# A change to a kernel

A Trainium2 kernel in Tile. Each change is traced through the code before it is run; then its result is given, and at the end why.

## The inputs

From the reference program:

~~~python
D_MODEL = 1024
BATCH = 1
SEQ = 256
DEPTH = 2
CHUNK = 64
LEFT_CHUNKS = 8
BAND = (LEFT_CHUNKS + 1) * CHUNK
HEAD_DIM = 64
N_HEADS_A = 8
N_HEADS_C = 8
WIDTH_A = N_HEADS_A * HEAD_DIM
WIDTH_C = N_HEADS_C * HEAD_DIM
POOL_WINDOWS = (2, 4, 8, 16)
N_POOL_GROUPS = 4
POOL_GROUP_DIM = 128
WIDTH_B = N_POOL_GROUPS * POOL_GROUP_DIM
REL_CLIP = 128
N_REL = 2 * REL_CLIP + 1
N_BRANCHES = 3
D_FF = 2816
Q_BLOCK = 128
N_MOD = 9
EPS = 1e-6
NEG_INF = -1e30
SPLIT_SIZES = (WIDTH_A, WIDTH_A, WIDTH_A, WIDTH_B, WIDTH_C, WIDTH_C, WIDTH_C, N_HEADS_C, N_BRANCHES * D_MODEL)
D_IN = sum(SPLIT_SIZES)
SPLIT_POINTS = tuple(int(p) for p in np.cumsum(SPLIT_SIZES)[:-1])
HEADS_PER_GROUP = 8
DILATION_GROUPS = ((128, 1), (512, 4), (2048, 16))
N_GROUPS = len(DILATION_GROUPS)
N_ATTN_HEADS = N_GROUPS * HEADS_PER_GROUP
QKV_WIDTH = N_ATTN_HEADS * HEAD_DIM
ATTN_OUT = HEADS_PER_GROUP * HEAD_DIM
CONV_WIDTH = D_MODEL
CONV_K = 3
NUM_BUCKETS = 32
MAX_DISTANCE = 2048
BLOCK = 128
def setup_inputs(seed=0):
    out = dict(first_inputs(seed))
    for name, value in second_inputs(seed + 1).items():
        if name != "x":
            out[name + "_2"] = value
    return out
def setup_inputs(seed=0):
    import zlib
    import numpy as np
    out = dict(_drawn_inputs(seed))
    spreads = {}
    factors = {'qk_gain': 7.405, 'pool_scale': 3.37}
    for name, (base, spread) in spreads.items():
        noise = np.random.default_rng([zlib.crc32(name.encode()), seed]).standard_normal(out[name].shape)
        drawn = base * np.exp(spread * noise) if base else spread * noise
        out[name] = __import__('jax').numpy.asarray(drawn.astype(out[name].dtype))
    for name, factor in factors.items():
        out[name] = (out[name] * factor).astype(out[name].dtype)
    return out
~~~

## The kernel

This version passes the check below.

~~~python
from contextlib import ExitStack
import numpy as np
import concourse.bass as bass
import concourse.tile as tile
from concourse import mybir
F32 = mybir.dt.float32
F32R = mybir.dt.float32r
I32 = mybir.dt.int32
AF = mybir.ActivationFunctionType
OP = mybir.AluOpType
AX = mybir.AxisListType
P = 128
D = 1024
KT = D // P
DFF = 2816
W1 = 6664
W2 = 9728
NH = 8
HD = 64
EPS = 1e-6
BIG = 1e30
NEG = -1e30
HL = 10
LAG = 7
RAW = 3
NS = 33
SLOT = 520
MM = 5
TP = 3
GE = 2
GK = 8
class Program:
    def __init__(self, tc, ctx, ins, out):
        self.tc, self.nc, self.i, self.out = tc, tc.nc, ins, out
        pool = lambda name, bufs, **kw: ctx.enter_context(tc.tile_pool(name=name, bufs=bufs, **kw))
        self.const = pool("const", 1)
        self.rawp = pool("raw", RAW)
        self.hlp = pool("hl", HL)
        self.slots = pool("slots", NS)
        self.modp = pool("mods", 1)
        self.adap = pool("ada", 2)
        self.smallp = pool("small", 40)
        self.mmp = pool("mm", MM, space=bass.MemoryType.PSUM)
        self.tpp = pool("tp", TP, space=bass.MemoryType.PSUM)
        self.dram = pool("dram", 1, space=bass.MemoryType.DRAM)
        self.n = 0
        self.units = {}
        self.pos = [0, 0]
        self.mods = {}
        self.zi = 0
        self.guard = None
    def name(self, s):
        self.n += 1
        return f"{s}{self.n}"
    def S(self, shape, dt=F32):
        t = self.slots.tile([P, SLOT], dt, tag="s", name=self.name("s"))
        n = int(np.prod(shape))
        ap = t[:, :n]
        if len(shape) == 2:
            ap = ap.rearrange("p (a b) -> p a b", a=shape[0])
        elif len(shape) == 3:
            ap = ap.rearrange("p (a b c) -> p a b c", a=shape[0], b=shape[1])
        return ap
    def small(self, n, dt=F32):
        t = self.smallp.tile([P, 8], dt, tag="m", name=self.name("m"))
        return t[:, :n]
    def mm(self):
        return self.mmp.tile([P, 512], F32, tag="mm", name=self.name("mm"))
    def tp(self):
        return self.tpp.tile([P, 512], F32, tag="tp", name=self.name("tp"))
    def behind(self, ins):
        if self.guard and self.guard[1] <= self.pos[0] < self.guard[2]:
            self.tc.add_manual_dep(ins.ins, self.guard[0].name, mybir.DependencyInfo(
                mybir.DependencyClass.NoSync, mybir.DependencyReason.DATA), reason="behind")
    def half(self, t, spec, a):
        nc = self.nc
        key = self.pos[t]
        self.pos[t] += 1
        if t == 0:
            w, off, ld, k0, nk, c0, n = spec
            if a == 0:
                raw = self.rawp.tile([P, 4 * SLOT], F32, tag="raw", name=self.name("raw"))
                raw = raw[:, :nk * n].rearrange("p (k n) -> p k n", k=nk)
                src = self.i[w]
                nc.sync.dma_start(raw, bass.AP(tensor=src.tensor, offset=src.offset + off + k0 * P * ld + c0,
                                               ap=[[ld, P], [P * ld, nk], [1, n]]))
                self.raw = raw
            h = nk // 2
            sl = self.raw[:, a * h:(a + 1) * h, :]
            hi = self.hlp.tile([P, 2 * SLOT], F32R, tag="hi", name=self.name("hi"))
            lo = self.hlp.tile([P, 2 * SLOT], F32R, tag="lo", name=self.name("lo"))
            hi = hi[:, :h * n].rearrange("p (k n) -> p k n", k=h)
            lo = lo[:, :h * n].rearrange("p (k n) -> p k n", k=h)
            for r in range(h) if n > 256 else range(0, h, 2):
                rs = [slice(r, r + 1)] if n > 256 else [slice(r, r + 2)]
                if n > SLOT:
                    rs = [(slice(r, r + 1), slice(c, c + 512)) for c in range(0, n, 512)]
                for q in rs:
                    q = (slice(None),) + (q if isinstance(q, tuple) else (q,))
                    nc.scalar.copy(hi[q], sl[q])
                    self.behind(nc.vector.tensor_sub(lo[q], sl[q], hi.bitcast(F32)[q]))
            self.units[key] = (spec, a, hi, lo)
        got = self.units[key]
        assert got[0] == spec and got[1] == a
        if t == 1:
            del self.units[key]
        return got[2], got[3]
    def mm3(self, ps, x, wh, wl, start, stop):
        xh, xl = x
        mm = self.nc.tensor.matmul
        mm(ps, xh, wh, start=start, stop=False)
        mm(ps, xh, wl, start=False, stop=False)
        mm(ps, xl, wh, start=False, stop=stop)
    def gemm(self, t, xT, specs, ps, k0=0, nk=None):
        total = sum(s[4] for s in specs)
        done = 0
        for spec in specs:
            n = spec[6]
            for a in range(2):
                yield
                hi, lo = self.half(t, spec, a)
                for r in range(spec[4] // 2):
                    self.mm3(ps[:, :n], xT[done], hi[:, r, :], lo[:, r, :], done == 0, done == total - 1)
                    done += 1
    def gemm_wide(self, t, xT, w, off, ps2, kts, nk):
        for k in kts:
            spec = (w, off, D, k, 2, 0, D)
            for a in range(2):
                yield
                hi, lo = self.half(t, spec, a)
                for j in range(2):
                    c = slice(j * 512, (j + 1) * 512)
                    self.mm3(ps2[j], xT[k + a], hi[:, 0, c], lo[:, 0, c], k + a == 0, k + a == nk - 1)
    @staticmethod
    def cols(w, off, ld, c0, n, nk=KT):
        if n <= 256:
            return [(w, off, ld, k, 8, c0, n) for k in range(0, nk, 8)]
        return [(w, off, ld, k, 4, c0, n) for k in range(0, nk, 4)]
    def transposes(self, srcs):
        p = self.tp()
        for j, s in enumerate(srcs):
            self.nc.tensor.transpose(p[:, j * P:(j + 1) * P], s, self.ident)
        return p[:, :len(srcs) * P].rearrange("p (a b) -> p a b", b=P)
    def hilo(self, src):
        a = src.shape[1]
        hi = self.S([a, P], F32R)
        lo = self.S([a, P], F32R)
        self.nc.scalar.copy(hi, src)
        self.nc.vector.tensor_sub(lo, src, hi.bitcast(F32))
        return [(hi[:, j, :], lo[:, j, :]) for j in range(a)]
    def hilo_T(self, src):
        m = src.shape[1]
        return self.hilo(self.transposes([src[:, j:j + P] for j in range(0, m, P)]))
    def rsqrt(self, ss, n, inv):
        v = self.nc.vector
        ms, y, mh, a = (self.small(n) for _ in range(4))
        v.tensor_scalar(ms, ss, inv, EPS, op0=OP.mult, op1=OP.add)
        v.tensor_scalar(y.bitcast(I32), ms.bitcast(I32), -0.5, float(0x5F3759DF), op0=OP.mult, op1=OP.add)
        v.tensor_scalar(mh, ms, -0.5, None, op0=OP.mult)
        for _ in range(3):
            if n == 1:
                v.tensor_scalar(a, y, mh, y, op0=OP.mult, op1=OP.mult)
            else:
                v.tensor_mul(a, y, y)
                v.tensor_mul(a, a, mh)
            v.scalar_tensor_tensor(y, a, 1.5, y, op0=OP.add, op1=OP.mult)
        return y
    def rstd_x(self, t):
        nc, x = self.nc, self.x[t]
        scr = self.S([512])
        ss = self.small(2)
        for j in range(2):
            nc.scalar.activation(scr, x[:, j * 512:(j + 1) * 512], AF.Square, accum_out=ss[:, j:j + 1])
        s = self.small(1)
        nc.vector.tensor_add(s, ss[:, 0:1], ss[:, 1:2])
        return self.rsqrt(s, 1, 1.0 / D)
    def norm(self, t, A, B):
        nc, x = self.nc, self.x[t]
        r = self.rstd_x(t)
        out = []
        for j in range(2):
            c = slice(j * 512, (j + 1) * 512)
            h = self.S([512])
            nc.vector.scalar_tensor_tensor(h, x[:, c], r, A[:, c], op0=OP.mult, op1=OP.mult)
            last = nc.vector.tensor_add(h, h, B[:, c])
            out += self.hilo_T(h)
        self.guard = (last.ins, self.pos[0] + GE, self.pos[0] + GE + GK)
        return out
    def residual(self, t, ps2, G):
        nc, x = self.nc, self.x[t]
        for j in range(2):
            c = slice(j * 512, (j + 1) * 512)
            d = self.S([512])
            nc.vector.tensor_mul(d, ps2[j], G[:, c])
            nc.vector.tensor_add(x[:, c], x[:, c], d)
    def ada(self, blk, l, v, j):
        nc = self.nc
        w, b, ca = (("w_ada", "b_ada", self.ca[0]), ("ada_w_2", "ada_b_2", self.ca[1]))[blk]
        w, b = self.i[w], self.i[b]
        ld = 9 * D
        c0 = v * D + j * 512
        z = self.z[self.zi % 2]
        self.zi += 1
        nc.gpsimd.dma_start(z[0:1, :], bass.AP(tensor=b.tensor, offset=b.offset + l * ld + c0, ap=[[ld, 1], [1, 512]]))
        part = self.adap.tile([P, 512], F32, tag="part", name=self.name("part"))
        for u in range(2):
            raw = self.rawp.tile([P, 4 * SLOT], F32, tag="raw", name=self.name("raw"))
            raw = raw[:, :2048].rearrange("p (k n) -> p k n", k=4)
            nc.sync.dma_start(raw, bass.AP(tensor=w.tensor, offset=w.offset + (l * D + u * 512) * ld + c0,
                                           ap=[[ld, P], [P * ld, 4], [1, 512]]))
            for k in range(4):
                kt = u * 4 + k
                self.behind(nc.vector.scalar_tensor_tensor(part, raw[:, k, :], ca[:, kt:kt + 1],
                                                           part if kt else z, op0=OP.mult, op1=OP.add))
        hi = self.S([512], F32R)
        lo = self.S([512], F32R)
        nc.scalar.copy(hi, part)
        nc.vector.tensor_sub(lo, part, hi.bitcast(F32))
        ps = self.tp()
        nc.tensor.matmul(ps, self.ones, hi, start=True, stop=False)
        nc.tensor.matmul(ps, self.ones, lo, start=False, stop=True)
        return ps
    def mod(self, sub, what, j):
        nc = self.nc
        blk, l, s = sub
        if j == 0:
            self.mods[sub, what] = self.modp.tile([P, D], F32, tag=what, name=self.name(what))
        dst = self.mods[sub, what][:, j * 512:(j + 1) * 512]
        ps = self.ada(blk, l, 3 * s + {"B": 0, "A": 1, "G": 2}[what], j)
        if what == "A":
            g = self.i[("norm_gain", "norm_g_2")[blk]]
            gb = self.S([512])
            nc.gpsimd.dma_start(gb, bass.AP(tensor=g.tensor, offset=g.offset + (l * 3 + s) * D + j * 512,
                                            ap=[[0, P], [1, 512]]))
            nc.vector.scalar_tensor_tensor(dst, ps, 1.0, gb, op0=OP.add, op1=OP.mult)
        else:
            nc.scalar.mul(dst, ps, 0.5 if what == "G" else 1.0)
    def ffn(self, t, sub):
        nc = self.nc
        blk, l, s = sub
        f = 0 if s == 0 else 1
        sfx = ("", "_2")[blk]
        m = self.mods
        hT = self.norm(t, m[sub, "A"], m[sub, "B"])
        g = []
        gT = {}
        def prep(i):
            n = min(512, DFF - i * 512)
            gT[i] = self.hilo_T(g[i][:, :n])
        off = (l * 2 + f) * D * DFF
        for j in range(6):
            n = min(512, DFF - j * 512)
            pg = self.mm()
            yield from self.gemm(t, hT, self.cols("ffn_w_gate" + sfx, off, DFF, j * 512, n), pg)
            gj = self.S([512])
            nc.scalar.activation(gj[:, :n], pg[:, :n], AF.Silu)
            pu = self.mm()
            yield from self.gemm(t, hT, self.cols("ffn_w_up" + sfx, off, DFF, j * 512, n), pu)
            nc.vector.tensor_mul(gj[:, :n], gj[:, :n], pu[:, :n])
            g.append(gj)
            if j == 4:
                prep(0)
        del hT
        o = [self.mm(), self.mm()]
        off = (l * 2 + f) * DFF * D
        xT = {}
        for i in range(6):
            for kk, pair in enumerate(gT.pop(i)):
                xT[i * 4 + kk] = pair
            if i + 1 < 6:
                prep(i + 1)
            nk = min(4, 22 - i * 4)
            yield from self.gemm_wide(t, xT, "ffn_w_down" + sfx, off, o, range(i * 4, i * 4 + nk, 2), 22)
        self.residual(t, o, m[sub, "G"])
    def heads_T(self, src, scale):
        p = self.transposes([src[:, j * P:(j + 1) * P] for j in range(4)])
        o = self.S([4, P])
        self.nc.scalar.mul(o, p, scale)
        return o
    def head_norm_T(self, ps, gain):
        nc = self.nc
        sq = self.S([512])
        nc.scalar.activation(sq, ps, AF.Square)
        ss = self.small(NH)
        nc.vector.tensor_reduce(ss, sq.rearrange("p (h e) -> p h e", h=NH), axis=AX.X, op=OP.add)
        r = self.rsqrt(ss, NH, 1.0 / HD)
        n = self.S([512])
        nc.vector.tensor_mul(n.rearrange("p (h e) -> p h e", h=NH), ps.rearrange("p (h e) -> p h e", h=NH),
                             r[:, :, None].to_broadcast([P, NH, HD]))
        return self.heads_T(n, gain)
    def head(self, x, h):
        return x[(h % 2) * HD:(h % 2 + 1) * HD, h // 2, :]
    def weigh(self, t, pv, ssum):
        nc = self.nc
        r = self.small(NH)
        nc.vector.reciprocal(r, ssum)
        o = self.S([512])
        nc.vector.tensor_mul(o.rearrange("p (h e) -> p h e", h=NH), pv.rearrange("p (h e) -> p h e", h=NH),
                             r[:, :, None].to_broadcast([P, NH, HD]))
        return self.hilo_T(o)
    def attend(self, t, qT, kT, V, extra, bias):
        nc = self.nc
        nk = t + 1
        g = 4 // nk
        pv = self.tp()
        ssum = self.small(NH)
        nmin = self.small(NH)
        for h0 in [a + b for a in range(0, NH, 2 * g) for b in range(2)]:
            heads = range(h0, h0 + 2 * g, 2)
            ps = self.tp()[:].rearrange("p (h k c) -> p h k c", h=g, k=nk)
            more = extra(h0, g, ps) if extra else []
            for i, (out, lhs, rhs) in enumerate(more):
                nc.tensor.matmul(out, lhs, rhs, start=i == 0, stop=False, skip_group_check=True)
            for hh, h in enumerate(heads):
                for k in range(nk):
                    nc.tensor.matmul(ps[:, hh, k, :], self.head(qT, h), self.head(kT[k], h),
                                     start=not more, stop=True, skip_group_check=True)
            e = self.S([g, nk * P])
            for hh, h in enumerate(heads):
                nc.vector.tensor_tensor_reduce(e[:, hh, :].rearrange("p (k c) -> p k c", k=nk), ps[:, hh], bias(h),
                                               scale=1.0, scalar=BIG, op0=OP.add, op1=OP.min,
                                               accum_out=nmin[:, h:h + 1])
                nc.scalar.activation(e[:, hh, :], e[:, hh, :], AF.Exp, bias=nmin[:, h:h + 1], scale=-1.0,
                                     accum_out=ssum[:, h:h + 1])
            p = self.transposes([e[:, hh, k * P:(k + 1) * P] for hh in range(g) for k in range(nk)])
            pT = self.S([4, P])
            nc.vector.tensor_copy(pT, p)
            for hh, h in enumerate(heads):
                for k in range(nk):
                    nc.tensor.matmul(pv[:, h * HD:(h + 1) * HD], pT[:, hh * nk + k, :],
                                     V[k][:, h * HD:(h + 1) * HD], start=k == 0, stop=k == nk - 1,
                                     skip_group_check=True)
        return self.weigh(t, pv, ssum)
    def toeplitz(self, tab, row0, rows, off, n, nrow, dst):
        self.nc.gpsimd.dma_start(dst, bass.AP(tensor=tab.tensor, offset=tab.offset + row0 * 384 + off,
                                              ap=[[tab.shape[1] - 1, P], [rows * 384, nrow], [1, n]]))
    def evac(self, ps, n=512):
        o = self.S([n])
        self.nc.scalar.copy(o, ps[:, :n])
        return o
    def gate(self, ps):
        e = self.S([512])
        self.nc.scalar.activation(e, ps, AF.Tanh, scale=0.5)
        return e
    def mixer1(self, t, sub):
        nc = self.nc
        _, l, s = sub
        m, sh = self.mods, self.shared
        off = l * D * W1
        hT = self.norm(t, m[sub, "A"], m[sub, "B"])
        cols = lambda c0, n=512: self.cols("w_in", off, W1, c0, n)
        if t == 0:
            sh.clear()
            qg = self.small(4)
            for a in range(2):
                src = self.i["qk_gain"]
                nc.gpsimd.dma_start(qg[a * HD:(a + 1) * HD, :],
                                    bass.AP(tensor=src.tensor, offset=src.offset + l * HD * 4, ap=[[4, HD], [1, 4]]))
            qs = self.small(4)
            nc.vector.tensor_scalar(qs, qg, -(HD ** -0.5), None, op0=OP.mult)
            fb = self.small(8)
            src = self.i["forget_bias"]
            nc.gpsimd.dma_start(fb, bass.AP(tensor=src.tensor, offset=src.offset + l * NH, ap=[[0, P], [1, NH]]))
            pc = self.small(4)
            nc.gpsimd.dma_start(pc, self.i["pool_scale"][l])
            sh.update(qg=qg, qs=qs, fb=fb, pc=pc)
        qg, qs = sh["qg"], sh["qs"]
        ps = {}
        def proj(name, c0, n=512):
            ps[name] = self.mm()
            yield from self.gemm(t, hT, cols(c0, n), ps[name])
        yield from proj("q", 0)
        qT = self.head_norm_T(ps.pop("q"), qs[:, 0:1])
        yield from proj("k", 512)
        sh["kA", t] = self.head_norm_T(ps.pop("k"), qg[:, 1:2])
        if t == 0:
            for a in range(2):
                for b, o in ((0, 256), (1, 128)):
                    d = self.S([4, P])
                    self.toeplitz(self.tab1[l], 4 * a, 1, o, P, 4, d)
                    sh["bias", b, a] = d
                nc.gpsimd.memset(sh["bias", 0, a][0:HD, :, HD:], BIG)
        yield from proj("v", 1024)
        sh["vA", t] = self.evac(ps.pop("v"))
        if t == 0:
            def bias(h):
                return sh["bias", 0, h // 4][:, h % 4, None, :]
        else:
            both = []
            for h in range(NH):
                both.append(None)
            def bias(h):
                if both[h] is None:
                    b = self.S([2, P])
                    nc.scalar.copy(b[:, 0, :], sh["bias", 1, h // 4][:, h % 4, :])
                    nc.scalar.copy(b[:, 1, :], sh["bias", 0, h // 4][:, h % 4, :])
                    both[h] = b
                return both[h]
        yA = self.attend(t, qT, [sh["kA", k] for k in range(t + 1)], [sh["vA", k] for k in range(t + 1)], None, bias)
        yield from proj("q", 2048)
        qT = self.head_norm_T(ps.pop("q"), qs[:, 2:3])
        yield from proj("k", 2560)
        sh["kC", t] = self.head_norm_T(ps.pop("k"), qg[:, 3:4])
        pv, pf = self.mm(), self.mm()
        done = 0
        for spec in [("w_in", off, W1, k, 4, 3072, 520) for k in (0, 4)]:
            for a in range(2):
                yield
                hi, lo = self.half(t, spec, a)
                for r in range(2):
                    self.mm3(pv, hT[done], hi[:, r, :512], lo[:, r, :512], done == 0, done == 7)
                    self.mm3(pf[:, :8], hT[done], hi[:, r, 512:], lo[:, r, 512:], done == 0, done == 7)
                    done += 1
        sh["vC", t] = self.evac(pv)
        z, n0, n1, ls = (self.small(8) for _ in range(4))
        v = nc.vector
        v.tensor_add(z, pf[:, :8], sh["fb"])
        v.scalar_tensor_tensor(n0, z, -1.0, z, op0=OP.mult, op1=OP.min)
        nc.scalar.activation(n1, n0, AF.Exp)
        nc.scalar.activation(n0, n1, AF.Ln, bias=1.0)
        v.scalar_tensor_tensor(ls, z, 0.0, n0, op0=OP.min, op1=OP.subtract)
        lh, ll = self.small(8, F32R), self.small(8, F32R)
        v.tensor_copy(lh, ls)
        v.tensor_sub(ll, ls, lh.bitcast(F32))
        sh["ls", t] = (lh, ll)
        def spread(part, h0, g, tri):
            o = self.S([g, P], F32R)
            nc.vector.tensor_mul(o, part.bitcast(F32)[:, h0:h0 + 2 * g - 1:2, None].to_broadcast([P, g, P]),
                                 tri.bitcast(F32)[:, None, :].to_broadcast([P, g, P]))
            return o
        def extra(h0, g, pt):
            more = []
            own = [sh["ls", t][part][:, h0:h0 + 2 * g - 1:2, None] for part in range(2)]
            for o in own:
                if t == 0:
                    more.append((pt[:, :, 0, :], self.mtri, o.to_broadcast([P, g, P])))
                else:
                    more.append((pt, self.mtri, o[:, :, None, :].to_broadcast([P, g, 2, P])))
            for part in range(2):
                more.append((pt[:, :, t, :], self.ones, spread(sh["ls", t][part], h0, g, self.tri)))
                if t == 1:
                    more.append((pt[:, :, 0, :], self.ones, spread(sh["ls", 0][part], h0, g, self.ntri)))
            return more
        cm = self.causal[:, None, :] if t == 0 else self.causal2
        yC = self.attend(t, qT, [sh["kC", k] for k in range(t + 1)], [sh["vC", k] for k in range(t + 1)], extra,
                         lambda h: cm)
        yield from proj("u", 1536)
        sh["u", t] = self.evac(ps.pop("u"))
        d = self.tp()[:].rearrange("p (g c) -> p g c", g=4)
        bands = []
        for b in ((0,), (2, 1))[t]:
            bt = self.S([4, P])
            nc.gpsimd.dma_start(bt, self.i["bands"][b])
            bands.append(bt)
        for g in range(4):
            for k in range(t + 1):
                nc.tensor.matmul(d[:, g, :], sh["u", k][:, g * P:(g + 1) * P], bands[k][:, g, :],
                                 start=k == 0, stop=k == t, skip_group_check=True)
        dT = self.S([4, P])
        nc.vector.tensor_copy(dT, d)
        wp = self.S([4, P])
        src = self.i["w_pool"]
        nc.gpsimd.dma_start(wp, bass.AP(tensor=src.tensor, offset=src.offset + l * 4 * P * P,
                                        ap=[[P, P], [P * P, 4], [1, P]]))
        y = self.tp()[:].rearrange("p (g c) -> p g c", g=4)
        for g in range(4):
            nc.tensor.matmul(y[:, g, :], wp[:, g, :], dT[:, g, :], start=True, stop=True, skip_group_check=True)
        yB = self.S([4, P])
        nc.vector.tensor_mul(yB, y, sh["pc"][:, :, None].to_broadcast([P, 4, P]))
        yB = self.hilo(yB)
        mT = []
        for j in range(2):
            for n, yT in enumerate((yA, yB, yC)):
                yield from proj("g", 3592 + n * D + j * 512)
                e = self.gate(ps.pop("g"))
                pb = self.mm()
                yield from self.gemm(t, yT, self.cols("w_branch", (l * 3 + n) * 512 * D, D, j * 512, 512, nk=4), pb)
                if n == 0:
                    acc = e
                nc.vector.scalar_tensor_tensor(e, e, 1.0, pb, op0=OP.add, op1=OP.mult)
                if n:
                    nc.vector.tensor_add(acc, acc, e)
            mT += self.hilo_T(acc)
        o = [self.mm(), self.mm()]
        yield from self.gemm_wide(t, mT, "w_out", l * D * D, o, range(0, KT, 2), KT)
        self.residual(t, o, m[sub, "G"])
    def mixer2(self, t, sub):
        nc = self.nc
        _, l, s = sub
        m, sh = self.mods, self.shared
        off = l * D * W2
        hT = self.norm(t, m[sub, "A"], m[sub, "B"])
        if t == 0:
            sh.clear()
            cw = self.const.tile([P, 3, KT], F32, tag=f"cw{l}", name=f"cw{l}")
            nc.gpsimd.dma_start(cw, self.i["conv_w_2"][l])
            sh["cw"] = cw
        ps = {}
        def proj(name, c0):
            ps[name] = self.mm()
            yield from self.gemm(t, hT, self.cols("w_in_2", off, W2, c0, 512), ps[name])
        qT = []
        for g in range(3):
            yield from proj("q", g * 512)
            qT.append(self.heads_T(self.evac(ps.pop("q")), -(HD ** -0.5)))
        for g in range(3):
            yield from proj("k", 1536 + g * 512)
            sh["k", g, t] = self.heads_T(self.evac(ps.pop("k")), 1.0)
        for g in range(3):
            yield from proj("v", 3072 + g * 512)
            sh["v", g, t] = self.evac(ps.pop("v"))
        nk = t + 1
        kw = nk * P
        pv = self.tp()
        nmin = self.small(NH)
        ssum = self.small(NH)
        parts = ((0, 3),) if t == 0 else ((0, 2), (2, 3))
        for h in range(NH):
            es = []
            for i, (g0, g1) in enumerate(parts):
                b = self.S([g1 - g0, kw])
                self.toeplitz(self.tab2, g0 * NH + h, NH, (256, 128)[t], kw, g1 - g0, b)
                p = self.tp()[:, :(g1 - g0) * kw].rearrange("p (g c) -> p g c", c=kw)
                for g in range(g0, g1):
                    for k in range(nk):
                        nc.tensor.matmul(p[:, g - g0, k * P:(k + 1) * P], self.head(qT[g], h),
                                         self.head(sh["k", g, k], h), start=True, stop=True, skip_group_check=True)
                nc.vector.tensor_tensor_reduce(b, p, b, scale=1.0, scalar=nmin[:, h:h + 1] if i else BIG,
                                               op0=OP.add, op1=OP.min, accum_out=nmin[:, h:h + 1])
                es.append(b)
            sums = self.small(2)
            for i, b in enumerate(es):
                nc.scalar.activation(b, b, AF.Exp, bias=nmin[:, h:h + 1], scale=-1.0,
                                     accum_out=sums[:, i:i + 1] if t else ssum[:, h:h + 1])
            if t:
                nc.vector.tensor_add(ssum[:, h:h + 1], sums[:, 0:1], sums[:, 1:2])
            i = 0
            for (g0, g1), b in zip(parts, es):
                blocks = [(g, k) for g in range(g0, g1) for k in range(nk)]
                pT = self.S([len(blocks), P])
                nc.vector.tensor_copy(pT, self.transposes([b[:, g - g0, k * P:(k + 1) * P] for g, k in blocks]))
                for c, (g, k) in enumerate(blocks):
                    nc.tensor.matmul(pv[:, h * HD:(h + 1) * HD], pT[:, c, :],
                                     sh["v", g, k][:, h * HD:(h + 1) * HD], start=i == 0, stop=i == 3 * nk - 1,
                                     skip_group_check=True)
                    i += 1
        del qT
        yA = self.weigh(t, pv, ssum)
        cw = sh["cw"]
        yC = []
        for j in range(2):
            yield from proj("c", 5632 + j * 512)
            u = self.evac(ps.pop("c"))
            yield from proj("h", 6656 + j * 512)
            nc.vector.tensor_mul(u, u, ps.pop("h"))
            tr = self.transposes([u[:, k * P:(k + 1) * P] for k in range(4)])
            uT = self.S([4, P + 2])
            nc.scalar.copy(uT[:, :, 2:], tr)
            if t == 0:
                nc.vector.memset(uT[:, :, :2], 0.0)
                halo = self.small(8).rearrange("p (a b) -> p a b", a=4)
                nc.vector.tensor_copy(halo, uT[:, :, P:])
                sh["halo", j] = halo
            else:
                nc.vector.tensor_copy(uT[:, :, :2], sh["halo", j])
            y = self.S([4, P])
            for k in range(4):
                kt = j * 4 + k
                nc.scalar.mul(y[:, k, :], uT[:, k, 2:], cw[:, 2, kt:kt + 1])
                for i in (1, 0):
                    nc.vector.scalar_tensor_tensor(y[:, k, :], uT[:, k, i:i + P], cw[:, i, kt:kt + 1], y[:, k, :],
                                                   op0=OP.mult, op1=OP.add)
            yield from proj("b", 4608 + j * 512)
            cb = self.evac(ps.pop("b"))
            nc.vector.tensor_mul(y, y, self.transposes([cb[:, k * P:(k + 1) * P] for k in range(4)]))
            yC += self.hilo(y)
        mT = []
        for j in range(2):
            acc = None
            for c0, yT, w, nkt in ((8704, yA, "w_attn_out_2", 4), (7680, yC, "w_conv_out_2", 8)):
                yield from proj("g", c0 + j * 512)
                e = self.gate(ps.pop("g"))
                pb = self.mm()
                yield from self.gemm(t, yT, self.cols(w, l * nkt * P * D, D, j * 512, 512, nk=nkt), pb)
                nc.vector.scalar_tensor_tensor(e, e, 1.0, pb, op0=OP.add, op1=OP.mult)
                if acc is None:
                    acc = e
                else:
                    nc.vector.tensor_add(acc, acc, e)
            mT += self.hilo_T(acc)
        o = [self.mm(), self.mm()]
        yield from self.gemm_wide(t, mT, "w_o_2", l * D * D, o, range(0, KT, 2), KT)
        self.residual(t, o, m[sub, "G"])
    def last(self, t):
        nc, x = self.nc, self.x[t]
        r = self.rstd_x(t)
        for j in range(2):
            c = slice(j * 512, (j + 1) * 512)
            o = self.S([512])
            nc.vector.scalar_tensor_tensor(o, x[:, c], r, self.fg[:, c], op0=OP.mult, op1=OP.mult)
            nc.scalar.dma_start(self.out[0, t * P:(t + 1) * P, c], o)
    def stream(self, t):
        for sub in self.subs:
            self.at[t] = sub
            self.count[t] = 0
            if sub[2] != 1:
                yield from self.ffn(t, sub)
            elif sub[0] == 0:
                yield from self.mixer1(t, sub)
            else:
                yield from self.mixer2(t, sub)
        self.last(t)
    def consts(self):
        nc, const = self.nc, self.const
        load = lambda ap, src, eng=nc.gpsimd: eng.dma_start(ap, src)
        self.ca = []
        for blk, name in enumerate(("c", "c_2")):
            c = const.tile([P, KT], F32, name=f"c{blk}")
            load(c, self.i[name], nc.sync)
            nc.scalar.activation(c, c, AF.Silu)
            self.ca.append(c)
        self.z = []
        for i in range(2):
            z = const.tile([P, 512], F32, name=f"z{i}")
            nc.vector.memset(z, 0.0)
            self.z.append(z)
        self.ones = const.tile([P, P], F32R, name="ones")
        one = self.S([P])
        nc.vector.memset(one, 1.0)
        nc.vector.tensor_copy(self.ones, one)
        self.ident = const.tile([P, P], F32, name="ident")
        load(self.ident, self.i["ident"], nc.scalar)
    def table(self, rows, n):
        one = self.dram.tile([1, n * 384], F32, name=self.name("row"))
        all_ = self.dram.tile([P, n * 384], F32, name=self.name("table"))
        src = one[:]
        self.nc.gpsimd.dma_start(bass.AP(tensor=src.tensor, offset=src.offset, ap=[[384, n], [1, 384]]), rows)
        self.nc.gpsimd.dma_start(all_[:], bass.AP(tensor=src.tensor, offset=src.offset, ap=[[0, P], [1, n * 384]]))
        return all_[:]
    def late_consts(self):
        nc, const = self.nc, self.const
        load = lambda ap, src: nc.gpsimd.dma_start(ap, src)
        tri = self.S([P])
        load(tri, self.i["tri"])
        self.tri, self.mtri, self.ntri = (const.tile([P, P], F32R, name=n) for n in ("tri", "mtri", "ntri"))
        nc.vector.tensor_copy(self.tri, tri)
        nc.vector.tensor_scalar(self.mtri, tri, -1.0, None, op0=OP.mult)
        nc.vector.tensor_scalar(self.ntri, tri, -1.0, None, op0=OP.add)
        self.causal2 = const.tile([P, 2, P], F32, name="causal2")
        load(self.causal2, self.i["causal"])
        self.causal = self.causal2[:, 1, :]
        self.tab1 = []
        for l in range(2):
            b = self.S([256])
            load(b[:NH], self.i["rel_bias"][l][:, :256])
            e = self.S([384])
            nc.vector.tensor_scalar(e[:NH, :P], b[:NH, 0:1].to_broadcast([NH, P]), -1.0, None, op0=OP.mult)
            nc.vector.tensor_scalar(e[:NH, P:], b[:NH], -1.0, None, op0=OP.mult)
            self.tab1.append(self.table(e[:NH], NH))
        rb = self.S([24])
        load(rb[:32], self.i["rel_bias_2"])
        oh = self.S([384])
        load(oh[:32], self.i["onehot"])
        mk = self.S([384])
        load(mk[:24], self.i["masks"])
        p = self.tp()
        nc.tensor.matmul(p[:24, :384], rb[:32], oh[:32], start=True, stop=True)
        nc.vector.tensor_sub(mk[:24], mk[:24], p[:24, :384])
        self.tab2 = self.table(mk[:24], 24)
    def build(self):
        nc = self.nc
        self.subs = [(b, l, s) for b in range(2) for l in range(2) for s in range(3)]
        self.at, self.count, self.shared = {}, {}, {}
        self.consts()
        first = self.subs[0]
        for what in "AB":
            for j in range(2):
                self.mod(first, what, j)
        self.x = []
        for t in range(2):
            x = self.const.tile([P, D], F32, name=f"x{t}")
            nc.scalar.dma_start(x, self.i["x"][0, t * P:(t + 1) * P, :])
            self.x.append(x)
        gens = [self.stream(0), self.stream(1)]
        jobs = []
        seen = None
        late = False
        step = 0
        alive = True
        while alive:
            if next(gens[0], "end") == "end":
                alive = False
            elif self.at[0] != seen:
                seen = self.at[0]
                start = step
                n = self.subs.index(seen)
                jobs = [(seen, "G", 0), (seen, "G", 1)]
                if n + 1 < len(self.subs):
                    jobs += [(self.subs[n + 1], w, j) for w in "AB" for j in range(2)]
            if step >= LAG:
                next(gens[1])
            if not late and step == 12:
                late = True
                self.late_consts()
            if alive and step - start > LAG + 2 and (step - start - LAG - 3) % 6 == 0 and jobs:
                self.mod(*jobs.pop(0))
            if alive and n + 1 == len(self.subs) and step - start == 50:
                self.fg = self.modp.tile([P, D], F32, tag="A", name="fg")
                g = self.i["final_g_2"]
                nc.gpsimd.dma_start(self.fg, bass.AP(tensor=g.tensor, offset=g.offset, ap=[[0, P], [1, D]]))
            step += 1
        for _ in gens[1]:
            pass
_PLAIN = ["x", "w_ada", "b_ada", "norm_gain", "ffn_w_gate", "ffn_w_up", "ffn_w_down", "w_in", "forget_bias", "w_pool",
          "w_branch", "w_out", "ada_w_2", "ada_b_2", "norm_g_2", "ffn_w_gate_2", "ffn_w_up_2", "ffn_w_down_2",
          "w_in_2", "w_conv_out_2", "w_attn_out_2", "w_o_2", "rel_bias_2", "final_g_2"]
def _constants():
    p = np.arange(P)
    f = np.float32
    out = {"ident": np.eye(P, dtype=f), "tri": (p[:, None] <= p[None, :]).astype(f)}
    causal = np.zeros((P, 2, P), f)
    causal[:, 1] = np.where(p[None, :] > p[:, None], BIG, 0.0)
    out["causal"] = causal
    bands = np.zeros((3, P, 4, P), f)
    for g, w in enumerate((2, 4, 8, 16)):
        s, t = np.arange(2 * P)[:, None], np.arange(2 * P)[None, :]
        count = np.minimum(t + 1, w).astype(f)
        m = np.where((s <= t) & (s > t - w), f(1) / count, f(0)).astype(f) - (s == t).astype(f)
        bands[0, :, g], bands[1, :, g], bands[2, :, g] = m[:P, :P], m[P:, P:], m[:P, P:]
    out["bands"] = bands
    d = 256 - np.arange(384)
    near = np.maximum(d, 0)
    far = np.maximum(near, 1).astype(f)
    large = 16 + (np.log(far / 16) / np.log(2048 / 16) * 16).astype(np.int32)
    bucket = np.where(near < 16, near, np.minimum(large, 31))
    out["onehot"] = (np.arange(32)[:, None] == bucket[None, :]).astype(f)
    ok = np.stack([(d >= 0) & (d <= w) & (d % r == 0) for w, r in ((128, 1), (512, 4), (2048, 16))])
    out["masks"] = np.repeat(np.where(ok, 0.0, BIG).astype(f), 8, axis=0)
    return out
def kernel(**inputs):
    import concourse.bacc as _bacc
    from concourse.bass_utils import run_bass_kernel_spmd as _run
    a = {k: np.ascontiguousarray(inputs[k]) for k in _PLAIN}
    lay = lambda v: np.ascontiguousarray(v)
    for c in ("c", "c_2"):
        a[c] = lay(np.asarray(inputs[c]).reshape(KT, P).T)
    a["qk_gain"] = lay(np.asarray(inputs["qk_gain"]).transpose(0, 2, 1))
    a["pool_scale"] = lay(np.asarray(inputs["pool_scale"]).reshape(2, 4, P).transpose(0, 2, 1))
    a["conv_w_2"] = lay(np.asarray(inputs["conv_w_2"]).reshape(2, 3, KT, P).transpose(0, 3, 1, 2))
    a["rel_bias"] = lay(np.asarray(inputs["rel_bias"])[:, :, ::-1])
    a.update(_constants())
    nc = _bacc.Bacc("TRN2", target_bir_lowering=False, num_devices=1)
    arrays, ins = {}, {}
    for name, v in a.items():
        arrays[f"in_{name}_dram"] = v
        ins[name] = nc.dram_tensor(f"in_{name}_dram", v.shape, mybir.dt.from_np(v.dtype), kind="ExternalInput").ap()
    out = nc.dram_tensor("out_0_dram", (1, 256, D), F32, kind="ExternalOutput").ap()
    with tile.TileContext(nc) as tc, ExitStack() as ctx:
        Program(tc, ctx, ins, out).build()
    r = _run(nc, [arrays], core_ids=[0])
    return r.results[0]["out_0_dram"]
~~~

## The check

Each version is built for the chip and then run in the instruction-level simulator with its race detector on. The run must end, and the outputs must be finite and agree with the reference within bounds. A version can fail by a data race, a semaphore race, a deadlock, NaN or inf, wrong values, a read of memory that it has not written, or a refusal by the build. The simulator fills memory that was never written with NaN and refuses most reads of bytes that still belong to an earlier tile. Tile gives a tile its slot at its first write; tiles of one tag take their slots in the order in which the code first writes them, while other ready work may be reordered; a deadlock over slots is found when the kernel is built.

## Change 1, to the kernel above

~~~diff
--- before.py
+++ after.py
@@ -23,12 +23,15 @@
 HL = 10
 LAG = 7
 RAW = 3
-NS = 33
+NS = 27
 SLOT = 520
-MM = 5
-TP = 3
-GE = 2
-GK = 8
+NA = 6
+MM = 4
+TP = 2
+AT = 2
+PV = 1
+GE = 3
+GK = 4
 class Program:
     def __init__(self, tc, ctx, ins, out):
         self.tc, self.nc, self.i, self.out = tc, tc.nc, ins, out
@@ -37,11 +40,13 @@
         self.rawp = pool("raw", RAW)
         self.hlp = pool("hl", HL)
         self.slots = pool("slots", NS)
+        self.attp = pool("att", NA)
         self.modp = pool("mods", 1)
         self.adap = pool("ada", 2)
         self.smallp = pool("small", 40)
         self.mmp = pool("mm", MM, space=bass.MemoryType.PSUM)
         self.tpp = pool("tp", TP, space=bass.MemoryType.PSUM)
+        self.atp = pool("atp", AT, space=bass.MemoryType.PSUM)
         self.dram = pool("dram", 1, space=bass.MemoryType.DRAM)
         self.n = 0
         self.units = {}
@@ -52,8 +57,8 @@
     def name(self, s):
         self.n += 1
         return f"{s}{self.n}"
-    def S(self, shape, dt=F32):
-        t = self.slots.tile([P, SLOT], dt, tag="s", name=self.name("s"))
+    def S(self, shape, dt=F32, att=False):
+        t = (self.attp if att else self.slots).tile([P, SLOT if not att else 512], dt, tag="a" if att else "s", name=self.name("s"))
         n = int(np.prod(shape))
         ap = t[:, :n]
         if len(shape) == 2:
@@ -66,6 +71,10 @@
         return t[:, :n]
     def mm(self):
         return self.mmp.tile([P, 512], F32, tag="mm", name=self.name("mm"))
+    def at(self):
+        return self.atp.tile([P, 512], F32, tag="at", name=self.name("at"))
+    def pv(self):
+        return (self.mm, self.tp, self.at)[PV]()
     def tp(self):
         return self.tpp.tile([P, 512], F32, tag="tp", name=self.name("tp"))
     def behind(self, ins):
@@ -136,8 +145,8 @@
         if n <= 256:
             return [(w, off, ld, k, 8, c0, n) for k in range(0, nk, 8)]
         return [(w, off, ld, k, 4, c0, n) for k in range(0, nk, 4)]
-    def transposes(self, srcs):
-        p = self.tp()
+    def transposes(self, srcs, att=False):
+        p = self.at() if att else self.tp()
         for j, s in enumerate(srcs):
             self.nc.tensor.transpose(p[:, j * P:(j + 1) * P], s, self.ident)
         return p[:, :len(srcs) * P].rearrange("p (a b) -> p a b", b=P)
@@ -302,12 +311,12 @@
         nc = self.nc
         nk = t + 1
         g = 4 // nk
-        pv = self.tp()
+        pv = self.pv()
         ssum = self.small(NH)
         nmin = self.small(NH)
         for h0 in [a + b for a in range(0, NH, 2 * g) for b in range(2)]:
             heads = range(h0, h0 + 2 * g, 2)
-            ps = self.tp()[:].rearrange("p (h k c) -> p h k c", h=g, k=nk)
+            ps = self.at()[:].rearrange("p (h k c) -> p h k c", h=g, k=nk)
             more = extra(h0, g, ps) if extra else []
             for i, (out, lhs, rhs) in enumerate(more):
                 nc.tensor.matmul(out, lhs, rhs, start=i == 0, stop=False, skip_group_check=True)
@@ -315,15 +324,15 @@
                 for k in range(nk):
                     nc.tensor.matmul(ps[:, hh, k, :], self.head(qT, h), self.head(kT[k], h),
                                      start=not more, stop=True, skip_group_check=True)
-            e = self.S([g, nk * P])
+            e = self.S([g, nk * P], att=True)
             for hh, h in enumerate(heads):
                 nc.vector.tensor_tensor_reduce(e[:, hh, :].rearrange("p (k c) -> p k c", k=nk), ps[:, hh], bias(h),
                                                scale=1.0, scalar=BIG, op0=OP.add, op1=OP.min,
                                                accum_out=nmin[:, h:h + 1])
                 nc.scalar.activation(e[:, hh, :], e[:, hh, :], AF.Exp, bias=nmin[:, h:h + 1], scale=-1.0,
                                      accum_out=ssum[:, h:h + 1])
-            p = self.transposes([e[:, hh, k * P:(k + 1) * P] for hh in range(g) for k in range(nk)])
-            pT = self.S([4, P])
+            p = self.transposes([e[:, hh, k * P:(k + 1) * P] for hh in range(g) for k in range(nk)], att=True)
+            pT = self.S([4, P], att=True)
             nc.vector.tensor_copy(pT, p)
             for hh, h in enumerate(heads):
                 for k in range(nk):
@@ -391,7 +400,7 @@
                 both.append(None)
             def bias(h):
                 if both[h] is None:
-                    b = self.S([2, P])
+                    b = self.S([2, P], att=True)
                     nc.scalar.copy(b[:, 0, :], sh["bias", 1, h // 4][:, h % 4, :])
                     nc.scalar.copy(b[:, 1, :], sh["bias", 0, h // 4][:, h % 4, :])
                     both[h] = b
@@ -424,7 +433,7 @@
         v.tensor_sub(ll, ls, lh.bitcast(F32))
         sh["ls", t] = (lh, ll)
         def spread(part, h0, g, tri):
-            o = self.S([g, P], F32R)
+            o = self.S([g, P], F32R, att=True)
             nc.vector.tensor_mul(o, part.bitcast(F32)[:, h0:h0 + 2 * g - 1:2, None].to_broadcast([P, g, P]),
                                  tri.bitcast(F32)[:, None, :].to_broadcast([P, g, P]))
             return o
@@ -511,16 +520,16 @@
             sh["v", g, t] = self.evac(ps.pop("v"))
         nk = t + 1
         kw = nk * P
-        pv = self.tp()
+        pv = self.pv()
         nmin = self.small(NH)
         ssum = self.small(NH)
         parts = ((0, 3),) if t == 0 else ((0, 2), (2, 3))
         for h in range(NH):
             es = []
             for i, (g0, g1) in enumerate(parts):
-                b = self.S([g1 - g0, kw])
+                b = self.S([g1 - g0, kw], att=True)
                 self.toeplitz(self.tab2, g0 * NH + h, NH, (256, 128)[t], kw, g1 - g0, b)
-                p = self.tp()[:, :(g1 - g0) * kw].rearrange("p (g c) -> p g c", c=kw)
+                p = self.at()[:, :(g1 - g0) * kw].rearrange("p (g c) -> p g c", c=kw)
                 for g in range(g0, g1):
                     for k in range(nk):
                         nc.tensor.matmul(p[:, g - g0, k * P:(k + 1) * P], self.head(qT[g], h),
@@ -537,8 +546,8 @@
             i = 0
             for (g0, g1), b in zip(parts, es):
                 blocks = [(g, k) for g in range(g0, g1) for k in range(nk)]
-                pT = self.S([len(blocks), P])
-                nc.vector.tensor_copy(pT, self.transposes([b[:, g - g0, k * P:(k + 1) * P] for g, k in blocks]))
+                pT = self.S([len(blocks), P], att=True)
+                nc.vector.tensor_copy(pT, self.transposes([b[:, g - g0, k * P:(k + 1) * P] for g, k in blocks], att=True))
                 for c, (g, k) in enumerate(blocks):
                     nc.tensor.matmul(pv[:, h * HD:(h + 1) * HD], pT[:, c, :],
                                      sh["v", g, k][:, h * HD:(h + 1) * HD], start=i == 0, stop=i == 3 * nk - 1,
@@ -601,7 +610,7 @@
             nc.scalar.dma_start(self.out[0, t * P:(t + 1) * P, c], o)
     def stream(self, t):
         for sub in self.subs:
-            self.at[t] = sub
+            self.now[t] = sub
             self.count[t] = 0
             if sub[2] != 1:
                 yield from self.ffn(t, sub)
@@ -670,7 +679,7 @@
     def build(self):
         nc = self.nc
         self.subs = [(b, l, s) for b in range(2) for l in range(2) for s in range(3)]
-        self.at, self.count, self.shared = {}, {}, {}
+        self.now, self.count, self.shared = {}, {}, {}
         self.consts()
         first = self.subs[0]
         for what in "AB":
@@ -690,8 +699,8 @@
         while alive:
             if next(gens[0], "end") == "end":
                 alive = False
-            elif self.at[0] != seen:
-                seen = self.at[0]
+            elif self.now[0] != seen:
+                seen = self.now[0]
                 start = step
                 n = self.subs.index(seen)
                 jobs = [(seen, "G", 0), (seen, "G", 1)]
~~~

### Trace

1. The diff, hunk by hunk.
   - Constants: `NS` 33→27, new `NA = 6`, `MM` 5→4, `TP` 3→2, new `AT = 2`, `PV = 1`, `GE` 2→3, `GK` 8→4.
   - New pools: `att` (SBUF, tag "a", 512 wide) and `atp` (PSUM, tag "at").
   - `S` takes `att`; new methods `at()` and `pv()`; `transposes` takes `att`.
   - `attend`: `pv` from `self.pv()`, scores from `at()`, `e` and `pT` from `att`.
   - `mixer1`: joined bias tiles and `spread` tiles move to `att`.
   - `mixer2`: `b` and `pT` move to `att`, `p` to `at()`, `pv` to `self.pv()`.
   - `self.at` dictionary becomes `self.now` in `stream` and `build`.

2. Names. Would the method `at()` be shadowed by the old dictionary? `self.now[t] = sub`, `self.now, self.count, self.shared = {}, {}, {}` and both reads in `build` are renamed. No `self.at[...]` remains. `(self.mm, self.tp, self.at)[PV]()` selects `self.tp` for 1, and no attribute named `pv` is assigned. Closed.

3. Space. PSUM: 4+2+2 = 8 tiles of 512 fp32, one 2 KiB bank each; the Trainium skill gives 8 banks per partition. SBUF: before 33·2080 = 68640 bytes; now 27·2080 + 6·2048 = 56160 + 12288 = 68448. It shrinks.

4. Shapes in 512-wide att tiles: `e` is [4,128] or [2,256] = 512; joined bias 256; `spread` at most 512; mixer2 `b` 3·128 = 384 or 2·256 = 512; `pT` at most 4·128 = 512. The 520-wide case is only `uT` (4·130), still on "s". Closed.

5. Test for a slot deadlock. The first unexecuted instruction in code order can always get its slot if the tiles of the tag with an accessor still to come, counted in code order, never exceed the pool's count, since later tiles of the tag cannot go first. So live tiles in code order decide it.
   - Tag "a": `attend` has no yield. Mixer1 C at t=1 writes four `spread` tiles, then matmuls read them, then `e`, then `pT`: at most 4 needed. Mixer1 A at t=1 needs bias, `e`, next bias: 3. The list `both` keeps references, but each tile is read for one head only, and releases depend on accessors. Mixer2 at t=1 needs two `b` plus one `pT`: 3. All within 6.

6. Tag "at", 2 slots: `ps` is last read by the reductions before the transposes write `p`. Mixer2 at t=1 has `p` for part 0 read before part 1 is written. At most 1 is needed.
   Tag "tp", 2 slots: `pv` is held through `attend`, whose other PSUM tiles are now "at". In `weigh`, `pv` is read into `o` before `hilo_T` takes a tp. Pooling uses `d` then `y`; `ada` uses one. No yield lies inside a tp lifetime. Closed.

7. Tag "mm", 4 slots, two interleaved streams. Each stream's largest hold is two: `o` pairs in ffn and mixers, or `pv, pf`. In ffn `pg` is last read by Silu before `pu`'s first matmul, and `u` and `e` evacuate before the next projection. 2+2 = 4, exactly enough.

8. Tag "s", 27 slots, ffn. Number half-units within a submodule; stream 1 is 7 behind. At unit 43 stream 0 holds hT 4, g1..g5 5, gT0 2 = 11; stream 1 at 36 holds 4+5 = 9. Total 20, plus 2 for an `ada` hi/lo if one fell there: 22. Later the g tiles drain. The early constants at step 12 add few. Closed.

9. Tag "s", mixer1. q 1–4, k 5–8, v 9–12, q 13–16, k 17–20, v/f 21–24, u 25–28, six gate/branch groups of 6 to 64, out 65–72.
   - Unit 19 (stream 1 attends A): hT 8, kA0, vA0 and 4 bias 6, yA0 2, stream 0 qT 1, stream 1 q/k/v 3 = 20.
   - Unit 31 (stream 1 attends C): hT 8, yA 4, yC0 2, yB0 2, u0 1, k/v/q of C 5 = 22.
   - Unit 35 (stream 1 pools): hT 8, yA 4, yC 4, yB0 2, u0, acc0, u1, two bands = 23.
   - Unit 45: hT 8, y pairs 12, two acc, two e = 24.
   - Unit 51: hT 8, y pairs 12, first mT pair 2, acc0, acc1, e1 = 25. yA0 frees at 52.
   - `mod` calls fall at units 10, 16, 22, 28, 34, 40; the count at 28 is 21+2, at 40 it is 22+2. Peak 25, below 27.

10. Tag "s", mixer2, where demand is widest. q to 12, k to 24, v to 36, attend at 36; c 37–40, h 41–44.
   - Unit 36: hT 8, q0 3, k0 3, v0 3, q1 3, k1 3, v1 1 = 24; then `weigh` after q0 is done, so 21 plus at most 2.
   - Unit 40: hT 8, k0 and v0 6, q1 and k1 6, v1 2 (units 28 and 32 of stream 1), yA0 2, `u` 1 = 25. The last `mod` job (B, second half) runs at the end of this step: `hi` and `lo` make 27.
   - Does a 28th appear? `part` is in `ada`, `z` is const, and B takes no `gb`. Exactly 27.
   - Unit 43: v1 becomes 3, so 26; stream 1's attend takes no "s" tile, and then 15 are freed before `o` and its pair.

11. Mixer2 afterwards. Unit 71: hT 8, yA 4, yC 8, acc0, e0, acc1 = 23. Unit 78: 20 + mT 2 + acc1 + e1 + acc0 = 25. yA0 frees at 80. Within 27; no cycle.

12. `GE`, `GK`. The edge goes from the norm's earlier vector add to later-traced vector instructions, because `self.guard` is set before `behind` is called. It always points forward in code and does not upset step 5. Raw (3), hl (10) and small (40) are used as before: eight weight units live against 10.

13. Values. Could the move disturb accumulation? The skill's PSUM page says a starting matmul clears written bits of its whole bank and quadrants. Two groups open at once in one bank and quadrant would suffer if both start. In `pv` each head's group runs to its stop before the next head starts, and two live tiles never share a bank. `extra` starts only its first matmul in `ps`, and its score matmuls use `start=not more`. In its t=0 C case the first matmul covers all four heads' columns. All reads in `e`, `pT` and `b` follow full writes of the same slices.

14. Weighing. No unwritten read, no illegal operand, no out-of-space. The riskiest place is the "s" pool at mixer2 unit 40, filled to exactly 27, closed by `b = self.S([g1 - g0, kw], att=True)` and `pT` leaving that pool. The "mm" pool is equally tight at 4 and closes by the two-per-stream bound. The forecast is a pass, with residual risk of a miscounted slot giving a deadlock.

Verdict before the run: it passes the check (chance of passing: 86 in 100).

### Result

The version passed the check.

## Why change 1 passed

A near version deadlocked:

~~~text
DeadlockException: Deadlock detected!
Tile s2995_15105 (needed by I-15107, InstTensorCopy from kernel.py::226) is waiting for a slot of tag 's' of pool 'slots' (bufs=25); all of that tag's slots are held by s2721_13834, s2722_13835, s2725_13846, s2726_13847, s2764_14043, s2765_14044, s2768_14055, s2769_14056, s2794_14176, s2812_14272, s2818_14294, s2836_14390, s2842_14412, s2862_14511, s2868_14533, s2880_14607, s2884_14622, s2903_14720, s2907_14735, s2924_14825, s2928_14840, s2975_14998, s2976_14999, s2986_15067, s2990_15082.
[cut]
~~~

From that version to this one:

~~~diff
--- before.py
+++ after.py
@@ -24,11 +24,11 @@
 LAG = 7
 RAW = 3
-NS = 25
+NS = 27
 SLOT = 520
-NA = 8
+NA = 6
 MM = 4
 TP = 2
 AT = 2
-PV = 0
+PV = 1
 GE = 3
 GK = 4
~~~

The tightest place is tag "s" in `mixer2` at unit 40. By the code, live tiles are `hT` 8, stream 0's k and v 6, stream 1's q and k 6, stream 1's v 2, stream 0's `yA` pair 2 and `u` 1: 25. The last `self.mod(*jobs.pop(0))` then runs and `ada` takes `hi` and `lo`, reaching 27. `NS = 27` is the line that holds them.

The near version had `NS = 25`. Its message fits that count: all 25 slots are held, as four hi/lo pairs (8), 13 single tiles, one pair (s2975, s2976), then s2986 and s2990. The waiting `InstTensorCopy` is `nc.scalar.copy(hi, part)` in `ada`: the message gives only the line number, 226, and counting the file's lines puts that statement there. That `hi` is the 26th tile and `lo` would be the 27th, while each of the holders still has a read in code that comes later.

The rule comes from the message and the checker: tiles of one tag are first written in code order, so the tag is safe if live tiles, counted in code order, do not outnumber the slots, and can deadlock if they do. `NA` and `PV` also differ, but the message names only tag 's' of pool 'slots'. The effect of changing those two alone is not run.

On a chip. No chip run of this version is shown, and a pass in the simulator leaves that open.

The trace in hindsight. The forecast was right. Step 10 decided it: its 25 before `ada` equals the message's 25 holders, and its 27 equals `NS`.

Step 5's "bias, `e`, next bias: 3" is 2, since the first bias tile is read before the second is written. Its "two `b` plus one `pT`: 3" is 2, since the transposes finish reading the first `b` before `pT` is written. Both err on the safe side.

Step 14's "closed by `b = self.S([g1 - g0, kw], att=True)` and `pT` leaving that pool" is false for unit 40, where neither stream has a live `b` or `pT`; `NS = 27` closes it. Those moves relieve units 36 and 43.

The result settles the step 14 doubt of a miscounted slot.

To carry over. When a change shrinks a shared Tile slot pool, count the tag's live tiles in code order across both interleaved streams. Include helpers such as `ada` that run between their units, and compare the peak with the pool's `bufs`.
